# A change to a kernel

A Trainium2 kernel in Tile. Each change is traced through the code before it is run; then its result is given, and at the end why.

## The inputs

From the reference program:

~~~python
D_MODEL = 2048
BATCH = 1
SEQ = 256
DEPTH = 1
ATT_HEAD_DIM = 64
ATT_Q_HEADS = 16
ATT_KV_HEADS = 4
ATT_GROUP = ATT_Q_HEADS // ATT_KV_HEADS
WINDOW = 128
ATT_BLOCK = WINDOW
ATT_WIDTH = ATT_Q_HEADS * ATT_HEAD_DIM
KV_WIDTH = ATT_KV_HEADS * ATT_HEAD_DIM
POOL_WINDOWS = (2, 4, 8, 16)
POOL_GROUPS = len(POOL_WINDOWS)
POOL_WIDTH = D_MODEL // 2
POOL_GROUP_DIM = POOL_WIDTH // POOL_GROUPS
D_INNER = D_MODEL
SSM_HEAD_DIM = 64
SSM_HEADS = D_INNER // SSM_HEAD_DIM
SSM_GROUPS = 4
HEADS_PER_GROUP = SSM_HEADS // SSM_GROUPS
D_STATE = 128
CONV_K = 4
CHUNK = 128
CONV_CH = D_INNER + 2 * SSM_GROUPS * D_STATE
N_BRANCH = 3
D_FF = -(-8 * D_MODEL // (3 * 256)) * 256
EPS = 1e-6
IN_WIDTHS = (ATT_WIDTH, KV_WIDTH, KV_WIDTH, POOL_WIDTH, D_INNER, CONV_CH, SSM_HEADS, N_BRANCH * D_MODEL)
IN_COLS = sum(IN_WIDTHS)
kernel_name = 'hybrid_gated_swa_pool_ssd_block'
_drawn_inputs = setup_inputs
def setup_inputs(seed: int = 0) -> dict:
    key = jax.random.key(seed)
    ks = jax.random.split(key, 24)
    f32 = jnp.float32
    def nrm(k, shape, scale):
        return jax.random.normal(k, shape, f32) * scale
    dt0 = jnp.exp(jax.random.uniform(ks[6], (DEPTH, SSM_HEADS), f32, np.log(1e-3), np.log(1e-1)))
    dt_bias = dt0 + jnp.log(-jnp.expm1(-dt0))
    a_log = jnp.log(jax.random.uniform(ks[7], (DEPTH, SSM_HEADS), f32, 1.0, 16.0))
    return {
        'x': nrm(ks[0], (BATCH, SEQ, D_MODEL), 1.0),
        'ln1_w': 1.0 + nrm(ks[1], (DEPTH, D_MODEL), 0.05),
        'w_in': nrm(ks[2], (DEPTH, D_MODEL, IN_COLS), D_MODEL ** -0.5),
        'attn_sink': nrm(ks[3], (DEPTH, ATT_Q_HEADS), 0.5),
        'conv_w': nrm(ks[4], (DEPTH, CONV_K, CONV_CH), CONV_K ** -0.5),
        'conv_b': nrm(ks[5], (DEPTH, CONV_CH), 0.02),
        'dt_bias': dt_bias,
        'a_log': a_log,
        'd_skip': 1.0 + nrm(ks[8], (DEPTH, SSM_HEADS), 0.1),
        'ssm_norm_w': 1.0 + nrm(ks[9], (DEPTH, D_INNER), 0.05),
        'pool_w': nrm(ks[10], (DEPTH, POOL_GROUPS, POOL_GROUP_DIM, POOL_GROUP_DIM), POOL_GROUP_DIM ** -0.5),
        'pool_scale': 1.0 + nrm(ks[11], (DEPTH, POOL_WIDTH), 0.1),
        'w_attn_br': nrm(ks[12], (DEPTH, ATT_WIDTH, D_MODEL), ATT_WIDTH ** -0.5),
        'w_pool_br': nrm(ks[13], (DEPTH, POOL_WIDTH, D_MODEL), POOL_WIDTH ** -0.5),
        'w_ssm_br': nrm(ks[14], (DEPTH, D_INNER, D_MODEL), D_INNER ** -0.5),
        'w_out': nrm(ks[15], (DEPTH, D_MODEL, D_MODEL), D_MODEL ** -0.5),
        'ln2_w': 1.0 + nrm(ks[16], (DEPTH, D_MODEL), 0.05),
        'w_gate_up': nrm(ks[17], (DEPTH, D_MODEL, 2 * D_FF), D_MODEL ** -0.5),
        'w_down': nrm(ks[18], (DEPTH, D_FF, D_MODEL), D_FF ** -0.5),
        'final_w': 1.0 + nrm(ks[19], (D_MODEL,), 0.05),
    }
def setup_inputs(seed=0):
    import zlib
    import numpy as np
    out = dict(_drawn_inputs(seed))
    spreads = {}
    factors = {'attn_sink': 8.0, 'conv_b': 4.188}
    for name, (base, spread) in spreads.items():
        noise = np.random.default_rng([zlib.crc32(name.encode()), seed]).standard_normal(out[name].shape)
        drawn = base * np.exp(spread * noise) if base else spread * noise
        out[name] = __import__('jax').numpy.asarray(drawn.astype(out[name].dtype))
    for name, factor in factors.items():
        out[name] = (out[name] * factor).astype(out[name].dtype)
    return out
~~~

## The kernel

This version passes the check below. Parts that the changes do not touch are left out, as marked.

~~~python
from collections import deque
from contextlib import ExitStack
import numpy as np
import concourse.bass as bass
import concourse.tile as tile
from concourse import mybir
from concourse._compat import with_exitstack
F32 = mybir.dt.float32
F32R = mybir.dt.float32r
AF = mybir.ActivationFunctionType
ALU = mybir.AluOpType
AX = mybir.AxisListType
P = 128
D = 2048
SEQ = 256
T = SEQ // P
EPS = 1e-6
KD = D // P
HD = 64
KVH = 4
QG = 4
C_Q = 0
C_K = 1024
C_V = 1280
C_U = 1536
C_Z = 2560
C_XBC = 4608
C_DT = 7680
C_G = 7712
NB = 512
POOL_WINDOWS = (2, 4, 8, 16)
PADW = 16
SSM_HEADS = 32
GROUPS = 4
HPG = 8
DFF = 5632
FB = DFF // NB
SHARE = 1.4 / 1024
FF_PARTS = (range(0, 4), range(4, 8), range(8, FB))
NEG = -1e30
K_LE = 0
K_GT = 128
K_MC = 256
K_MP = 384
K_IV = 512
K_N = K_IV + 4 * PADW
def constants():
    c = np.zeros((P, K_N), np.float32)
    r = np.arange(P)
    c[:, K_LE:K_LE + P] = r[:, None] <= r[None, :]
    c[:, K_GT:K_GT + P] = r[:, None] > r[None, :]
    c[:, K_MC:K_MC + P] = np.where(r[None, :] > r[:, None], 0.0, NEG)
    c[:, K_MP:K_MP + P] = np.where(r[None, :] <= r[:, None], 0.0, NEG)
    for g, w in enumerate(POOL_WINDOWS):
        n = np.minimum(np.arange(PADW) + 1, w).astype(np.float32)
        c[:, K_IV + g * PADW:K_IV + (g + 1) * PADW] = np.float32(1.0) / n
    return np.concatenate([np.eye(P, dtype=np.float32), c], axis=1)
@with_exitstack
def hybrid_block(ctx: ExitStack, tc: tile.TileContext, ins, out):
    nc = tc.nc
    pe, dve, act, pool, sp = nc.tensor, nc.vector, nc.scalar, nc.gpsimd, nc.sync
    const = ctx.enter_context(tc.tile_pool(name="const", bufs=1))
    wpool = ctx.enter_context(tc.tile_pool(name="wpool", bufs=1))
    work = ctx.enter_context(tc.tile_pool(name="work", bufs=1))
    small = ctx.enter_context(tc.tile_pool(name="small", bufs=1))
    dram = ctx.enter_context(tc.tile_pool(name="dram", bufs=1, space=bass.MemoryType.DRAM))
    early_pool = ExitStack()
    early = early_pool.enter_context(tc.tile_pool(name="early", bufs=1))
    ps_acc = ctx.enter_context(tc.tile_pool(name="ps_acc", bufs=4, space=bass.MemoryType.PSUM))
    ps_tr = ctx.enter_context(tc.tile_pool(name="ps_tr", bufs=2, space=bass.MemoryType.PSUM))
    ps_sm = ctx.enter_context(tc.tile_pool(name="ps_sm", bufs=2, space=bass.MemoryType.PSUM))
    def k4(shape, dt=F32, name="k4"):
        return work.tile([P, *shape], dt, tag="k4", name=name, bufs=22)
    def k2(shape, dt=F32, name="k2", tag="k2", bufs=6):
        return work.tile([P, *shape], dt, tag=tag, name=name, bufs=bufs)
    def k1(shape, dt=F32, name="k1", tag="k1", bufs=6):
        return early.tile([P, *shape], dt, tag=tag, name=name, bufs=bufs)
    def tiny(shape, name, bufs=2):
        return small.tile([P, *shape], F32, tag=name, name=name, bufs=bufs)
    def acc():
        return ps_acc.tile([P, NB], F32, tag="acc", name="acc")
    def tr():
        return ps_tr.tile([P, NB], F32, tag="tr", name="tr")
    def sm():
        return ps_sm.tile([P, NB], F32, tag="sm", name="sm")
    def bc(ap, shape):
        while ap.ndim < len(shape):
            ap = ap.unsqueeze(ap.ndim)
        return ap.broadcast_to(shape)
    tasks = deque()
    spare = [0.0]
    def later(fn, cost=0.0):
        tasks.append((fn, cost))
    def pause(cost):
        tasks.append((lambda: None, cost))
    def side(share):
        spare[0] = min(spare[0] + share, 4.0)
        if tasks and spare[0] > 0:
            fn, cost = tasks.popleft()
            spare[0] -= cost
            fn()
    def finish_tasks():
        while tasks:
            tasks.popleft()[0]()
        spare[0] = 0.0
    def split(src, hi, lo, scale=None):
        if scale is None:
            a = act.copy(hi, src)
            b = dve.tensor_tensor(lo, src, hi.bitcast(F32), ALU.subtract)
        else:
            a = act.activation(hi, src, AF.Copy, scale=scale)
            b = dve.scalar_tensor_tensor(lo, src, scale, hi.bitcast(F32), ALU.mult, ALU.subtract)
        return a.ins, b.ins
    def weights(loads, shape, pieces=2):
        raw = wpool.tile([P, *shape], F32, tag="raw", name="raw", bufs=3)
        for to, src in loads:
            sp.dma_start(to(raw), src)
        n, cols = shape
        parts = []
        for h in range(pieces):
            a, b = h * (n // pieces), (h + 1) * (n // pieces)
            hi = wpool.tile([P, b - a, cols], F32R, tag="whi", name="whi", bufs=5)
            lo = wpool.tile([P, b - a, cols], F32R, tag="wlo", name="wlo", bufs=5)
            split(raw[:, a:b], hi, lo)
            parts.append((a, b, hi, lo))
        return parts
    def rows(w, k0, n, c0, cols):
        return w[k0 * P:(k0 + n) * P, c0:c0 + cols].rearrange("(k p) c -> p k c", p=P)
    def turned(w, k0, n, c0, cols):
        return [
            (b, w[(k0 + b) * P:(k0 + b + 4) * P, c0:c0 + cols].rearrange("(p k) c -> p k c", k=4))
            for b in range(0, n, 4)
        ]
    def turned_loads(w, k0, c0, cols):
        return lambda i, n: [
            ((lambda r, b=b: r[:, b:b + 4, :]), src) for b, src in turned(w, k0 + i, n, c0, cols)
        ]
    class Pairs:
        def __init__(self, n, name):
            self.t = [k4([2, 2, SEQ], F32R, name) for _ in range(n // 2)]
        def need(self, k):
            pass
        def both(self, k):
            return self.t[k // 2][:, k % 2].rearrange("p a s -> p (a s)")
        def hi(self, k):
            return self.t[k // 2][:, k % 2, 0, :]
        def lo(self, k):
            return self.t[k // 2][:, k % 2, 1, :]
    class Parts:
        def __init__(self, n, name):
            self.waiting = set()
            self.t = [
                (k4([4, SEQ], F32R, f"{name}_hi"), k4([4, SEQ], F32R, f"{name}_lo")) for _ in range(n // 4)
            ]
        def need(self, k):
            while k // 4 in self.waiting:
                tasks.popleft()[0]()
        def hi(self, k):
            return self.t[k // 4][0][:, k % 4, :]
        def lo(self, k):
            return self.t[k // 4][1][:, k % 4, :]
        def two(self, k):
            hi, lo = self.t[k // 4]
            return hi[:, k % 4:k % 4 + 2, :], lo[:, k % 4:k % 4 + 2, :]
    def three(o, xh, xl, yh, yl, first, last):
        pe.matmul(o, lhsT=xh, rhs=yh, start=first, stop=False)
        pe.matmul(o, lhsT=xh, rhs=yl, start=False, stop=False)
        pe.matmul(o, lhsT=xl, rhs=yh, start=False, stop=last)
    def tokens_block(a, nk, loads_of, cols, accs=None):
        accs = accs or [acc() for _ in range(T)]
        step = 8 if cols <= 256 else 4
        for i in range(0, nk, step):
            n = min(step, nk - i)
            a.need(i)
            pieces = weights(loads_of(i, n), [n, cols])
            for s, e, hi, lo in pieces:
                for t in range(T):
                    tok = slice(t * P, (t + 1) * P)
                    for j in range(e - s):
                        k = i + s + j
                        three(
                            accs[t][:, :cols], a.hi(k)[:, tok], a.lo(k)[:, tok], hi[:, j, :], lo[:, j, :],
                            k == 0, k == nk - 1,
                        )
                side((e - s) * cols * SHARE)
        return accs
    def plain_loads(w, k0, c0, cols):
        return lambda i, n: [(lambda r: r[:, :, :], rows(w, k0 + i, n, c0, cols))]
    def block_forms(a, pairs):
        out = {}
        def forms_of(p):
            y = k2([2, T, P], F32, "fy")
            for k in range(2):
                dve.tensor_tensor(
                    y[:, k].rearrange("p t s -> p (t s)"),
                    a.hi(2 * p + k).bitcast(F32), a.lo(2 * p + k).bitcast(F32), ALU.add,
                )
            f = k2([4, P], F32, "ff4")
            dve.tensor_tensor(f[:, 1], y[:, 0, 1], y[:, 1, 1], ALU.subtract)
            dve.tensor_tensor(f[:, 2], f[:, 1], y[:, 0, 0], ALU.subtract)
            dve.tensor_tensor(f[:, 0], f[:, 2], y[:, 1, 0], ALU.add)
            dve.tensor_tensor(f[:, 3], y[:, 0, 0], y[:, 0, 1], ALU.subtract)
            t = late.tile([P, 2, 4, P], F32R, tag="forms", name="forms", bufs=4)
            split(f, t[:, 0], t[:, 1])
            out[p] = t
        for p in pairs:
            later(lambda p=p: forms_of(p), 3.0)
        return out
    def block_loads(w, k, cols, moved):
        k0 = k // 4 * 4
        return [
            (
                (lambda r, j=j: r[:, 2 * j:2 * j + 2, :]),
                turned(w, k0, 4, c, NB)[0][1][:, k - k0:k - k0 + 2, :] if moved else rows(w, k, 2, c, NB),
            )
            for j, c in enumerate(cols)
        ]
    def block_weights(loads):
        raw = late.tile([P, 4, NB], F32, tag="sraw", name="sraw", bufs=1)
        for to, src in loads:
            sp.dma_start(to(raw), src)
        vu = late.tile([P, 2, NB], F32, tag="vu", name="vu", bufs=1)
        out = []
        def part(src):
            hi = wpool.tile([P, 2, NB], F32R, tag="whi", name="whi", bufs=5)
            lo = wpool.tile([P, 2, NB], F32R, tag="wlo", name="wlo", bufs=5)
            split(src, hi, lo)
            out.extend((hi[:, i], lo[:, i]) for i in range(2))
        part(raw[:, 0:2])
        dve.tensor_tensor(vu, raw[:, 0::3], raw[:, 2:3].broadcast_to([P, 2, NB]), ALU.add)
        part(vu)
        dve.tensor_tensor(raw[:, 2], vu[:, 0], raw[:, 3], ALU.add)
        dve.tensor_tensor(raw[:, 0], raw[:, 2], raw[:, 1], ALU.add)
        part(raw[:, 0::2])
        hi = late.tile([P, NB], F32R, tag="shi", name="shi", bufs=2)
        lo = late.tile([P, NB], F32R, tag="slo", name="slo", bufs=2)
        split(raw[:, 3], hi, lo)
        out.append((hi, lo))
        return out
    def two_blocks(a, forms, w, k0, cols, nk, moved=True):
        if forms is None:
            q2, q4, q3, q8 = tr(), tr(), sm(), sm()
            seven, s1, u2, u3, s5 = [], None, None, None, None
        else:
            q1, q7, q5, q6 = tr(), tr(), sm(), sm()
            q2, q4, q3, q8 = acc(), acc(), acc(), acc()
            seven = [0, 1]
        plain = list(range(len(seven), nk // 2))
        share = len(plain) // max(len(seven), 1)
        order = [] if seven else plain
        for i, p in enumerate(seven):
            order += [p] + plain[i * share:(i + 1) * share]
        for p in order:
            ka, kb = 2 * p, 2 * p + 1
            a.need(ka)
            if p in seven:
                while p not in forms:
                    tasks.popleft()[0]()
                f = forms[p]
                b11, b21, v, u, z, w_, b22 = block_weights(block_loads(w, k0 + ka, cols, moved))
                first, last = p == seven[0], p == seven[-1]
                tok = [slice(t * P, (t + 1) * P) for t in range(T)]
                def form(i):
                    return f[:, 0, i], f[:, 1, i]
                def tile_(k, t):
                    return a.hi(k)[:, tok[t]], a.lo(k)[:, tok[t]]
                for q, x, y, ends in (
                    (q1, tile_(ka, 0), b11, True),
                    (q7, form(3), u, True),
                    (q5, form(1), v, True),
                    (q6, form(2), w_, True),
                    (q2, tile_(kb, 0), b21, False),
                    (q4, tile_(kb, 1), z, False),
                    (q3, form(0), b22, False),
                ):
                    three(q, *x, *y, first, last and ends)
                if last:
                    s1, u2, u3, s5 = (k2([NB], F32, n) for n in ("s1", "u2", "u3", "s5"))
                    act.copy(s1, q1)
                    dve.tensor_tensor(u2, q6, s1, ALU.add)
                    dve.tensor_tensor(u3, q7, u2, ALU.add)
                    dve.tensor_tensor(s5, q5, u2, ALU.subtract)
                    dve.tensor_tensor(u2, q5, u3, ALU.subtract)
            else:
                for j, (_, _, hi, lo) in enumerate(weights(block_loads(w, k0 + ka, cols, moved), [4, NB])):
                    for t in range(T):
                        q = ((q2, q4), (q3, q8))[j][t]
                        for k in range(2):
                            xh, xl = a.hi(ka + k)[:, t * P:(t + 1) * P], a.lo(ka + k)[:, t * P:(t + 1) * P]
                            three(
                                q, xh, xl, hi[:, k], lo[:, k],
                                (q is q8 or not seven) and p == plain[0] and k == 0, p == plain[-1] and k == 1,
                            )
                    side(0.9 * 1024 * SHARE)
        return ((q2, s1), (q4, u3)), ((q3, s5), (q8, u2))
    def channels_piece(accs, a, k0, hi, lo):
        for j in range(hi.shape[1]):
            k = k0 + j
            for c in range(2):
                cols = slice(c * P, (c + 1) * P)
                pe.matmul(accs[c], lhsT=hi[:, j, cols], rhs=a.both(k), start=k == 0, stop=False)
                pe.matmul(accs[c][:, :SEQ], lhsT=lo[:, j, cols], rhs=a.hi(k), start=False, stop=k == KD - 1)
    def channels_sums(accs):
        sums = []
        for a_ in accs:
            s_ = k1([SEQ], F32, "cs", "cs", 3)
            act.copy(s_, a_[:, SEQ:])
            dve.tensor_tensor(s_, a_[:, :SEQ], s_, ALU.add)
            sums.append(s_)
        return sums
    def channels_block(a, loads_of):
        accs = [acc() for _ in range(2)]
        for i in range(0, KD, 8):
            for s, e, hi, lo in weights(loads_of(i), [8, 256]):
                channels_piece(accs, a, i + s, hi, lo)
                side((e - s) * 256 * SHARE)
        return channels_sums(accs)
    def plain_loads_c(w, c0):
        return lambda i: [(lambda r: r[:, :, :], rows(w, i, 8, c0, 256))]
    w_in = ins["w_in"][0]
    x_in = ins["x"][0].rearrange("(t p) c -> p t c", p=P)
    ones = const.tile([P, P], F32, name="ones")
    pool.memset(ones, 1.0)
    def keep_warm(n):
        p = sm()
        for _ in range(n):
            pe.matmul(p[:, :P], lhsT=ones, rhs=ones, start=True, stop=True)
    keep_warm(9)
    ident = const.tile([P, P], F32, name="ident")
    cst = early.tile([P, K_N], F32, name="cst")
    xs4 = [k4([T, NB], F32, "x") for _ in range(4)]
    vec = k2([2, P], F32, name="vec")
    r0 = 0
    VEC = {}
# ... lines 335 to 338 left out
    def vec_load(name):
        a, n = VEC[name]
        pool.dma_start(vec[a:a + n, 0, :], ins[name][0].rearrange("(a c) -> a c", c=P))
    act.dma_start(ident, ins["cst"][:, :P])
    ln1 = k2([P], F32, "ln1")
    act.dma_start(ln1[:KD, :], ins["ln1_w"][0].rearrange("(a c) -> a c", c=P))
    act.activation(tiny([1], "junk1"), ones[:, :1], AF.Square)
    vecs = const.tile([P, n_vec + 96], F32, name="vecs")
    vt = sm()
    ln1c = const.tile([P, KD], F32, name="ln1c")
    pe.transpose(vt[:, :KD], ln1[:KD, :], ident[:KD, :KD])
    dve.tensor_copy(ln1c, vt[:, :KD])
    def vcol(name, i):
        return vecs[:, VEC[name][0] + i:VEC[name][0] + i + 1]
    def convw(tap, i):
        c = n_vec + tap * 24 + i
        return vecs[:, c:c + 1]
    def rsqrt(ss, n, shape, name, more=EPS):
        v = tiny(shape, f"{name}_v", 1)
        r = tiny(shape, f"{name}_r", 1)
        q = tiny(shape, f"{name}_q", 1)
        dve.tensor_scalar(v, ss, 1.0 / n, more, ALU.mult, ALU.add)
        act.activation(r, v, AF.Sqrt)
        dve.reciprocal(r, r)
        dve.scalar_tensor_tensor(q, r, -0.5, r, ALU.mult, ALU.mult)
        dve.tensor_tensor(q, q, v, ALU.mult)
        dve.scalar_tensor_tensor(r, q, 1.5, r, ALU.add, ALU.mult)
        return r
    def transposed(block, k0, dst, scale=None):
        for kk in range(0, 4, 2):
            p = tr().rearrange("p (k s) -> p k s", k=2)
            for k in range(2):
                for t in range(T):
# ... lines 372 to 374 left out
            if scale is None:
                hi, lo = dst.two(k0 + kk)
                last = split(p, hi, lo)
            else:
                for k in range(2):
                    kt = k0 + kk + k
                    last = split(p[:, k, :], dst.hi(kt), dst.lo(kt), scale(kt))
        return last
    def turn(block, k0, dst, scale=None, queue=sp):
        mid = k4([4, T, P], F32, "mid")
        dst.waiting.add(k0 // 4)
        def move():
            for i in range(4):
                for j in range(4):
                    queue.dma_start(mid[32 * j:32 * j + 32, i], block[32 * i:32 * i + 32, :, j * P:(j + 1) * P])
        def parts():
            tt = k4([4, SEQ], F32, "tt")
            for t in range(T):
                dve.transpose(
                    tt.rearrange("p k (t i s) -> p t i k s", t=T, i=4)[:, t],
                    mid[:, :, t].rearrange("p i (c k) -> p i k c", k=4),
                )
            if scale is None:
                hi, lo = dst.t[k0 // 4]
                split(tt, hi, lo)
            else:
                for k in range(4):
                    split(tt[:, k, :], dst.hi(k0 + k), dst.lo(k0 + k), scale(k0 + k))
            dst.waiting.discard(k0 // 4)
        later(move)
        pause(5.0 if queue is sp else 7.0)
        later(parts, 3.8)
    h = Pairs(KD, "h")
    ss1 = tiny([T, 4], "ss1", 1)
    h_last = []
    def h_chunk(j):
        h_last[:] = transposed(xs4[j], 4 * j, h, lambda k: ln1c[:, k:k + 1])
    def x_squares(j):
        for t in range(T):
            junk = k2([NB], F32, "junk")
            if t:
                act.activation(junk, xs4[j][:, t, :], AF.Square, accum_out=ss1[:, t, j:j + 1])
            else:
                dve.scalar_tensor_tensor(
                    junk, xs4[j][:, t, :], 1.0, xs4[j][:, t, :], ALU.mult, ALU.mult, accum_out=ss1[:, t, j:j + 1]
                )
    le = cst[:, K_LE:K_LE + P]
    heads = const.tile([P, 3, SSM_HEADS], F32, name="heads")
    sink = const.tile([P, 16], F32, name="sink")
    nsink = const.tile([P, 16], F32, name="nsink")
    upto = const.tile([P, T, SSM_HEADS], F32, name="upto")
    upto_rows = dram.tile([T, SSM_HEADS, P], F32, name="upto_rows")
    rst = const.tile([P, SEQ], F32, name="rst")
# ... lines 428 to 434 left out
    norms = const.tile([P, 2, KD], F32, name="norms")
# ... lines 436 to 440 left out
    def vdt_loads(i, n):
        return [
            (lambda r: r[:, :, 0:256], rows(w_in, i, n, C_V, 256)),
            (lambda r: r[:, :, 256:288], rows(w_in, i, n, C_DT, 32)),
        ]
    vdt, kb = [acc() for _ in range(T)], [sm() for _ in range(2)]
    def vdt_piece(i, n):
        for s, e, hi, lo in weights(vdt_loads(i, n), [n, 288]):
            for t in range(T):
                tok = slice(t * P, (t + 1) * P)
                for j in range(e - s):
                    k = i + s + j
                    three(
                        vdt[t][:, :288], h.hi(k)[:, tok], h.lo(k)[:, tok], hi[:, j, :], lo[:, j, :],
                        k == 0, k == KD - 1,
                    )
    def k_piece(i):
        for s, e, hi, lo in weights([(lambda r: r[:, :, :], rows(w_in, i, 4, C_K, 256))], [4, 256], 1):
            channels_piece(kb, h, i, hi, lo)
# ... lines 460 to 483 left out
    v = early.tile([P, T, 256], F32, tag="v", name="v", bufs=1)
# ... lines 485 to 494 left out
    def times():
# ... lines 496 to 501 left out
        with tc.issue_after(first.ins):
            ea = const.tile([P, SSM_HEADS], F32, name="ea")
# ... lines 504 to 535 left out
    def vec_turn():
        vt2 = sm()
        pe.transpose(vt2[:, :n_vec], vec[:n_vec, 0, :], ident[:n_vec, :n_vec])
        pe.transpose(vt2[:, P:P + 96], vec[:96, 1, :], ident[:96, :96])
        dve.tensor_copy(vecs[:, :n_vec], vt2[:, :n_vec])
        dve.tensor_copy(vecs[:, n_vec:], vt2[:, P:P + 96])
# ... lines 542 to 559 left out
    def att_scores(j):
        for n in range(T):
# ... lines 562 to 564 left out
            S = k4([QG, w], F32, "S")
# ... lines 566 to 599 left out
    def att_turn(j, n):
        for s in range(n + 1):
            p = tr()
            for i in range(QG):
                pe.transpose(p[:, i * P:(i + 1) * P], att_s[j, n][:, i, s * P:(s + 1) * P], ident)
            pt = k2([QG, P], F32, "pt")
            (act.copy if s else dve.tensor_copy)(pt.rearrange("p a b -> p (a b)"), p)
            att_p[j, n, s] = pt.rearrange("p (i two) q -> p two i q", two=2)
    def att_values(j):
        o = sm()
        ov = o.rearrange("p (i s) -> p i s", i=2)
        for n in range(T):
# ... lines 612 to 620 left out
        hi, lo = att.two(2 * j)
# ... lines 622 to 629 left out
    def note():
        done[0] = 1
    later(note)
    def conv(a, ci, dst):
        x = k1([SEQ], F32, "cx", "cv", 4)
        c = k1([SEQ], F32, "cv", "cv", 4)
        dve.tensor_tensor(x, a[:, :SEQ], rst, ALU.mult)
        act.activation(c, x, AF.Identity, scale=convw(3, ci), bias=vcol("conv_b", ci))
        for tap in (2, 1, 0):
            d = 3 - tap
            dve.scalar_tensor_tensor(
                c[:, d:], x[:, :SEQ - d], convw(tap, ci), c[:, d:], ALU.mult, ALU.add
            )
        act.activation(dst, c, AF.Silu)
    BT, CT = [], []
    for b in range(4):
        for c, a in enumerate(channels_block(h, plain_loads_c(w_in, C_XBC + D + 256 * b))):
            d = k1([SEQ], F32, "bcT", "tk", 16)
            conv(a, 16 + 2 * b + c, d)
            (BT if b < 2 else CT).append(d)
    mix = {}
    def mix_rows(g):
        for c in range(T):
            mt = mix[c, g] = k4([HPG, P], F32, "mt")
            pool.dma_start(
                mt.rearrange("p a b -> p (a b)"),
                upto_rows[c, g * HPG:(g + 1) * HPG, :].rearrange("h l -> (h l)").partition_broadcast(P),
            )
    def mix_decays(c, g):
        mt = mix[c, g]
        for i in range(HPG):
            k = g * HPG + i
            act.activation(mt[:, i, :], mt[:, i, :], AF.Relu, scale=-1.0, bias=upto[:, c, k:k + 1])
        act.activation(mt, mt, AF.Exp, scale=-1.0)
    def mix_product(c, g):
        tok = slice(c * P, (c + 1) * P)
        p = sm()
        pe.matmul(p[:, :P], lhsT=BT[g][:, tok], rhs=CT[g][:, tok], start=True, stop=True)
        cb = k1([P], F32, "cb", "cb", 2)
        dve.tensor_tensor(cb, p[:, :P], le, ALU.mult)
        mt = mix[c, g]
        dve.tensor_tensor(mt, mt, cb.unsqueeze(1).broadcast_to([P, HPG, P]), ALU.mult)
    bnat = early.tile([P, GROUPS, P], F32, tag="bnat", name="bnat", bufs=1)
    def b_turn():
        p = tr()
        for g in range(GROUPS):
            pe.transpose(p[:, g * P:(g + 1) * P], BT[g][:, :P], ident)
        act.copy(bnat.rearrange("p a b -> p (a b)"), p)
# ... lines 678 to 680 left out
    def heads_of(ap):
        return ap.rearrange("p (h d) -> p h d", h=HPG)
    def ssd_turn(g, xT, rows_):
        src = xT.rearrange("p k (c j t) -> p c k j t", c=T, j=4)
        to = ys[g].rearrange("p c (k i s) -> p c k i s", k=4, i=4)
        for i in rows_:
            for j in range(4):
                dve.transpose(to[32 * j:32 * j + 32, :, :, i, :], src[32 * i:32 * i + 32, :, :, j, :])
    def ssd_x(c, g):
        yv = heads_of(ys[g][:, c, :])
        xdt = xdts[c, g] = k2([HPG, HD], F32, "xdt")
        dve.tensor_tensor(xdt, yv, bc(dt[:, c, g * HPG:(g + 1) * HPG], hv), ALU.mult)
        pool.tensor_tensor(yv, yv, bc(heads[:, 2, g * HPG:(g + 1) * HPG], hv), ALU.mult)
    def ssd_diag(c, g):
        p = sm()
        xdt, mt = xdts[c, g], mix[c, g]
        for i in range(HPG):
            pe.matmul(p[:, i * HD:(i + 1) * HD], lhsT=mt[:, i, :], rhs=xdt[:, i, :], start=True, stop=True)
        dve.tensor_tensor(ys[g][:, c, :], p, ys[g][:, c, :], ALU.add)
        if c == 0:
            dve.tensor_tensor(xdt, xdt, bc(dec[:, 1, g * HPG:(g + 1) * HPG], hv), ALU.mult)
    def ssd_state(g):
        p = sm()
        pe.matmul(p, lhsT=bnat[:, g, :], rhs=xdts[0, g].rearrange("p a b -> p (a b)"), start=True, stop=True)
        st = sts[g] = k2([NB], F32, "st")
        act.copy(st, p)
    def ssd_off(g):
        p = sm()
        pe.matmul(p, lhsT=CT[g][:, P:], rhs=sts[g], start=True, stop=True)
        off = k2([HPG, HD], F32, "off")
        dve.tensor_tensor(off, heads_of(p), bc(dec[:, 0, g * HPG:(g + 1) * HPG], hv), ALU.mult)
        yv = heads_of(ys[g][:, 1, :])
        pool.tensor_tensor(yv, yv, off, ALU.add)
    later(b_turn)
    for g in range(GROUPS):
        xT = k4([4, SEQ], F32, "xT")
        for b in range(2):
            for c, a in enumerate(channels_block(h, plain_loads_c(w_in, C_XBC + 512 * g + 256 * b))):
                conv(a, 4 * g + 2 * b + c, xT[:, 2 * b + c, :])
            spare[0] -= 3.4
        def start(g=g, xT=xT):
            ys.append(k4([T, NB], F32, "y"))
            ssd_turn(g, xT, (0, 1))
        later(lambda g=g: mix_rows(g))
        later(start, 2.7)
        later(lambda g=g: mix_decays(0, g))
        later(lambda g=g, xT=xT: ssd_turn(g, xT, (2, 3)), 2.7)
        later(lambda g=g: mix_product(0, g), 1.4)
        later(lambda g=g: (mix_decays(1, g), ssd_x(0, g)), 0.6)
        later(lambda g=g: (mix_product(1, g), ssd_x(1, g)), 2.0)
        later(lambda g=g: ssd_diag(0, g), 1.2)
        later(lambda g=g: (ssd_diag(1, g), ssd_state(g)), 0.6)
        later(lambda g=g: ssd_off(g), 0.6)
    m4 = []
    def gate(br, j):
        sg = k4([T, NB], F32, "sg")
        for t, a in enumerate(tokens_block(h, KD, plain_loads(w_in, 0, C_G + br * D + j * NB, NB), NB)):
            act.activation(sg[:, t, :], a, AF.Sigmoid, scale=rstd1[:, t:t + 1])
        return sg
    def two_gates(br, j):
        c0 = C_G + br * D + j * NB
        return [gate_of(sums) for sums in two_blocks(h, h_forms, w_in, 0, (c0, c0 + NB), KD, False)]
    def gate_of(sums):
        sg = k4([T, NB], F32, "sg")
        for t, (q, more) in enumerate(sums):
            dve.tensor_tensor(more, q, more, ALU.add)
            act.activation(sg[:, t, :], more, AF.Sigmoid, scale=rstd1[:, t:t + 1])
        return sg
    def branch(br, j, a_parts, w, sg, banks=None):
        if br == 0:
            m4.append(k4([T, NB], F32, "m"))
        nk = w.shape[0] // P
        for t, a in enumerate(tokens_block(a_parts, nk, plain_loads(w, 0, j * NB, NB), NB, banks)):
            if br == 0:
                dve.tensor_tensor(m4[j][:, t, :], a, sg[:, t, :], ALU.mult)
            else:
                dve.tensor_tensor(sg[:, t, :], a, sg[:, t, :], ALU.mult)
                pool.tensor_tensor(m4[j][:, t, :], m4[j][:, t, :], sg[:, t, :], ALU.add)
    def two_branches(j, sgs):
        for n, sums in enumerate(two_blocks(ssm, s_forms[0], ins["w_ssm_br"][0], 0, (j * NB, (j + 1) * NB), KD)):
            for t, (q, more) in enumerate(sums):
                dve.tensor_tensor(more, q, more, ALU.add)
                dve.tensor_tensor(more, more, sgs[n][:, t, :], ALU.mult)
                dve.tensor_tensor(m4[j + n][:, t, :], m4[j + n][:, t, :], more, ALU.add)
    for j in range(4):
        sg = gate(0, j)
        while not done[0]:
            tasks.popleft()[0]()
        branch(0, j, att, ins["w_attn_br"][0], sg)
    finish_tasks()
    po = Parts(8, "po")
    def pool_mix(pair):
        pw = ins["pool_w"][0].rearrange("g (c p) d -> p (g c) d", p=P)
        g0 = pair[0][0]
        w2 = weights([(lambda r: r[:, :, :], pw[:, 2 * g0:2 * g0 + 4])], [4, 256])
        for (g, mhi, mlo), (_, _, wh, wl) in zip(pair, w2):
            p = sm().rearrange("p (k s) -> p k s", k=2)
            for d in range(2):
                cols = slice(d * P, (d + 1) * P)
                for c in range(2):
                    three(p[:, d, :], wh[:, c, cols], wl[:, c, cols], mhi[:, c, :], mlo[:, c, :], c == 0, c == 1)
            for d in range(2):
                k = 2 * g + d
                split(p[:, d, :], po.hi(k), po.lo(k), vcol("pool_scale", k))
    pair = []
    for g, win in enumerate(POOL_WINDOWS):
        U = k4([2, PADW + SEQ], F32, "U")
        pool.memset(U[:, :, :PADW], 0.0)
        for c, a in enumerate(channels_block(h, plain_loads_c(w_in, C_U + 256 * g))):
            dve.tensor_tensor(U[:, c, PADW:], a[:, :SEQ], rst, ALU.mult)
        src, sh = U, 1
        while sh < win:
            s = k4([2, PADW + SEQ], F32, "Us")
            lo_ = 2 * sh - 1
            pool.tensor_tensor(s[:, :, lo_:], src[:, :, lo_:], src[:, :, lo_ - sh:PADW + SEQ - sh], ALU.add)
            src, sh = s, 2 * sh
        mx = k2([2, SEQ], F32, "mx")
        sv = src[:, :, PADW:]
        dve.scalar_tensor_tensor(mx, sv, 1.0 / win, U[:, :, PADW:], ALU.mult, ALU.subtract)
        fx = tiny([2, PADW], "fx")
        iv = cst[:, K_IV + g * PADW:K_IV + (g + 1) * PADW].unsqueeze(1).broadcast_to([P, 2, PADW])
        dve.tensor_tensor(fx, sv[:, :, :PADW], iv, ALU.mult)
        dve.tensor_tensor(mx[:, :, :PADW], fx, U[:, :, PADW:2 * PADW], ALU.subtract)
        hi, lo = k2([2, SEQ], F32R, "mx_hi"), k2([2, SEQ], F32R, "mx_lo")
        split(mx, hi, lo)
        pair.append((g, hi, lo))
        if g % 2:
            pause(9.0)
            later(lambda pair=pair: pool_mix(pair), 2.4)
            pair = []
    sg = gate(1, 0)
    finish_tasks()
    early_pool.close()
    late = ctx.enter_context(tc.tile_pool(name="late", bufs=1))
    h_forms = block_forms(h, (0, 1))
    branch(1, 0, po, ins["w_pool_br"][0], sg)
    sgs = two_gates(1, 1)
    branch(1, 1, po, ins["w_pool_br"][0], sgs[0], [tr(), tr()])
    branch(1, 2, po, ins["w_pool_br"][0], sgs[1], [sm(), sm()])
    ssg = tiny([T, GROUPS], "ssg", 1)
    ssm = Parts(KD, "ssm")
    s_forms = []
    def gated(g, accs):
        for t, a in enumerate(accs):
            sz = k2([NB], F32, "sz")
            act.activation(sz, a, AF.Silu, scale=rstd1[:, t:t + 1])
            dve.tensor_tensor(ys[g][:, t, :], ys[g][:, t, :], sz, ALU.mult)
            junk = k2([NB], F32, "junk")
            act.activation(junk, ys[g][:, t, :], AF.Square, accum_out=ssg[:, t, g:g + 1])
        def finish():
            rstd = rsqrt(ssg[:, :, g], NB, [T], "rsg")
            for t in range(T):
                dve.tensor_scalar(ys[g][:, t, :], ys[g][:, t, :], rstd[:, t:t + 1], None, ALU.mult)
        later(finish, 1.5)
        turn(ys[g], 4 * g, ssm, lambda k: norms[:, 0, k:k + 1], pool)
        if g == 0:
            s_forms.append(block_forms(ssm, (0, 1)))
    both = two_blocks(h, h_forms, w_in, 0, (C_G + D + 3 * NB, C_Z), KD, False)
    sg = gate_of(both[0])
    for q, more in both[1]:
        dve.tensor_tensor(more, q, more, ALU.add)
    gated(0, [more for _, more in both[1]])
    branch(1, 3, po, ins["w_pool_br"][0], sg, [tr(), tr()])
    for g in range(1, GROUPS):
        gated(g, tokens_block(h, KD, plain_loads(w_in, 0, C_Z + g * NB, NB), NB))
    sgs = two_gates(2, 0)
    finish_tasks()
    two_branches(0, sgs)
    sgs = two_gates(2, 2)
    mp = Parts(KD, "mp")
    for j in range(2):
        turn(m4[j], 4 * j, mp, queue=pool)
    two_branches(2, sgs)
    for j in range(2, 4):
        turn(m4[j], 4 * j, mp, queue=pool)
    x2 = []
    for j in range(4):
        xj = k4([T, NB], F32, "x2")
        pool.dma_start(xj, x_in[:, :, j * NB:(j + 1) * NB])
        x2.append(xj)
    ss2 = tiny([T, 4], "ss2", 1)
    x2p = Parts(KD, "x2p")
    forms = []
    def residual(j, accs):
        for t, a in enumerate(accs):
            dve.tensor_tensor(x2[j][:, t, :], a, x2[j][:, t, :], ALU.add)
            junk = k2([NB], F32, "junk")
            act.activation(junk, x2[j][:, t, :], AF.Square, accum_out=ss2[:, t, j:j + 1])
        turn(x2[j], 4 * j, x2p, lambda k: norms[:, 1, k:k + 1], pool)
        if j == 0:
            forms.append(block_forms(x2p, (0, 1)))
    w_out = ins["w_out"][0]
    for n, sums in enumerate(two_blocks(mp, None, w_out, 0, (0, NB), KD)):
        residual(n, [q for q, _ in sums])
    for j in range(2, 4):
        residual(j, tokens_block(mp, KD, turned_loads(w_out, 0, j * NB, NB), NB))
    ssum2 = tiny([T], "ssum2", 1)
    dve.tensor_reduce(ssum2, ss2, AX.X, ALU.add)
    rstd2 = rsqrt(ssum2, D, [T], "rs2")
    wgu, wd = ins["w_gate_up"][0], ins["w_down"][0]
    fw = []
    ss3 = tiny([T, 4], "ss3", 1)
    def down(j, c0, cols, i, accs):
        for t, a in enumerate(accs):
            x_ = x2[j][:, t, c0:c0 + cols]
            dve.tensor_tensor(x_, a[:, :cols], x_, ALU.add)
            if i is not None:
                junk = k2([cols], F32, "junk")
                act.activation(junk, x_, AF.Square, accum_out=ss3[:, t, i:i + 1])
                for c in range(c0, c0 + cols, 256):
                    dve.tensor_tensor(
                        x2[j][:, t, c:c + 256], x2[j][:, t, c:c + 256], fw[(j * NB + c) // 256], ALU.mult
                    )
    for some in FF_PARTS:
        f = Parts(4 * len(some), "f")
        for i, b in enumerate(some):
            a_ = k4([T, NB], F32, "ff")
            gates, ups = two_blocks(x2p, forms[0], wgu, 0, (b * NB, DFF + b * NB), KD)
            for t, (q, more) in enumerate(gates):
                dve.tensor_tensor(more, q, more, ALU.add)
                act.activation(a_[:, t, :], more, AF.Silu, scale=rstd2[:, t:t + 1])
            if b == FB - 1:
                act.activation(tiny([1], "junk1"), a_[:, 1, :1], AF.Square)
                act.activation(tiny([1], "junk1"), rstd2[:, :1], AF.Sqrt)
            for t, (q, more) in enumerate(ups):
                dve.tensor_tensor(more, q, more, ALU.add)
                dve.scalar_tensor_tensor(
                    a_[:, t, :], more, rstd2[:, t:t + 1], a_[:, t, :], ALU.mult, ALU.mult
                )
            turn(a_, 4 * i, f)
            if i == 0:
                f_forms = block_forms(f, (0, 1))
        k0, nk = 4 * some[0], 4 * len(some)
        last = some[-1] == FB - 1
        if last:
            for i in range(2):
                fw4 = k4([4, 256], F32, "fw")
                sp.dma_start(
                    fw4.rearrange("p a c -> p (a c)"),
                    ins["final_w"][i * 1024:(i + 1) * 1024].partition_broadcast(P),
                )
                fw.extend(fw4[:, c, :] for c in range(4))
        for j in (0,) if last else (0, 2):
            sums = two_blocks(f, f_forms, wd, k0, (j * NB, (j + 1) * NB), nk)
            for n in range(2):
                for q, more in sums[n]:
                    dve.tensor_tensor(more, q, more, ALU.add)
            for n in range(2):
                down(j + n, 0, NB, j + n if last else None, [more for _, more in sums[n]])
    down(2, 0, NB, 2, tokens_block(f, nk, turned_loads(wd, k0, 2 * NB, NB), NB, [tr(), tr()]))
    down(3, 0, 256, 3, tokens_block(f, nk, turned_loads(wd, k0, 3 * NB, 256), 256, [sm(), sm()]))
    wl = []
    for i in range(0, nk, 8):
        n = min(8, nk - i)
        raw = wpool.tile([P, n, 256], F32, tag="raw", name="raw", bufs=3)
        for b, src in turned(wd, k0 + i, n, 3 * NB + 256, 256):
            sp.dma_start(raw[:, b:b + 4, :], src)
        for b in range(0, n, 4):
            hi, lo = k4([4, 256], F32R, "wl_hi"), k4([4, 256], F32R, "wl_lo")
            split(raw[:, b:b + 4], hi, lo)
            wl.append((hi, lo))
    part = tiny([T], "part", 1)
    dve.tensor_reduce(part, ss3, AX.X, ALU.add)
    dve.tensor_scalar(part, part, 1.0 / D, EPS, ALU.mult, ALU.add)
    halves = tiny([T], "halves", 1)
    dve.tensor_scalar(halves, part, -0.5, None, ALU.mult)
    out_v = out[0].rearrange("(t p) c -> p t c", p=P)
    for t in range(T):
        tok = slice(t * P, (t + 1) * P)
        o = acc()[:, :256]
        for k in range(nk):
            hi, lo = wl[k // 4]
            three(o, f.hi(k)[:, tok], f.lo(k)[:, tok], hi[:, k % 4, :], lo[:, k % 4, :], k == 0, k == nk - 1)
        x_ = x2[3][:, t, 256:]
        dve.tensor_tensor(x_, o, x_, ALU.add)
        junk = k2([256], F32, "junk")
        ss = tiny([1], "ss_last")
        dve.scalar_tensor_tensor(junk, x_, 1.0, x_, ALU.mult, ALU.mult, accum_out=ss)
        rstd, more = tiny([1], "rs3_r"), part[:, t:t + 1]
        act.activation(rstd, ss, AF.Sqrt, scale=1.0 / D, bias=more)
        half, q = tiny([1], "rs3_v"), tiny([1], "rs3_q")
        dve.tensor_scalar(half, ss, -0.5 / D, halves[:, t:t + 1], ALU.mult, ALU.add)
# ... lines 963 to 969 left out
        for j in range(3):
            if j == 1:
                act.mul(x2[j][:, t, :], x2[j][:, t, :], rstd)
                act.dma_start(out_v[:, t, j * NB:(j + 1) * NB], x2[j][:, t, :])
            else:
                dve.tensor_scalar(x2[j][:, t, :], x2[j][:, t, :], rstd, None, ALU.mult)
                sp.dma_start(out_v[:, t, j * NB:(j + 1) * NB], x2[j][:, t, :])
_INS = [
    "x", "ln1_w", "w_in", "attn_sink", "conv_w", "conv_b", "dt_bias", "a_log", "d_skip", "ssm_norm_w",
    "pool_w", "pool_scale", "w_attn_br", "w_pool_br", "w_ssm_br", "w_out", "ln2_w", "w_gate_up", "w_down",
    "final_w",
]
def kernel(**inputs):
    import concourse.bacc as bacc
    from concourse.bass_utils import run_bass_kernel_spmd
    nc = bacc.Bacc("TRN2", target_bir_lowering=False, num_devices=1)
    arrays, aps = {}, {}
    given = {name: np.ascontiguousarray(inputs[name]) for name in _INS}
    given["cst"] = constants()
    for name, a in given.items():
        arrays[f"in_{name}_dram"] = a
        aps[name] = nc.dram_tensor(f"in_{name}_dram", a.shape, mybir.dt.from_np(a.dtype), kind="ExternalInput").ap()
    out = nc.dram_tensor("out_0_dram", (1, SEQ, D), F32, kind="ExternalOutput").ap()
# ... lines 993 to 997 left out
~~~

## The check

Each version is built for the chip and then run in the instruction-level simulator with its race detector on. The run must end, and the outputs must be finite and agree with the reference within bounds. A version can fail by a data race, a semaphore race, a deadlock, NaN or inf, wrong values, a read of memory that it has not written, or a refusal by the build. The simulator fills memory that was never written with NaN and refuses most reads of bytes that still belong to an earlier tile. Tile gives a tile its slot at its first write; tiles of one tag take their slots in the order in which the code first writes them, while other ready work may be reordered; a deadlock over slots is found when the kernel is built. The race detector takes semaphore waits and drains, with what follows from them, as order. Queue order serves between TensorE's matmuls and transposes, except in the row-tile case below; on another engine it does not order a compute instruction's write after an earlier compute instruction's read, whatever the distance. It also counts as data races, when nothing orders them, two engines on one PSUM bank and 32-partition quadrant, reads included; two matmuls from different row tiles of one tiling mode into one bank and quadrant; and two Pool instructions in which different Q7 cores both read or both write the same 16 partitions, the cores being counted from each operand's start partition. A wait on an engine's compute instruction covers its earlier compute instructions. Most reads of SBUF or PSUM bytes last written under another tensor's name are refused, padding included.

## Change 1, to the kernel above

~~~diff
--- before.py
+++ after.py
@@ -237,14 +237,13 @@
         split(raw[:, 3], hi, lo)
         out.append((hi, lo))
         return out
-    def two_blocks(a, forms, w, k0, cols, nk, moved=True):
+    def two_blocks(a, forms, w, k0, cols, nk, moved=True, seven=(0, 1)):
         if forms is None:
             q2, q4, q3, q8 = tr(), tr(), sm(), sm()
             seven, s1, u2, u3, s5 = [], None, None, None, None
         else:
             q1, q7, q5, q6 = tr(), tr(), sm(), sm()
             q2, q4, q3, q8 = acc(), acc(), acc(), acc()
-            seven = [0, 1]
         plain = list(range(len(seven), nk // 2))
         share = len(plain) // max(len(seven), 1)
         order = [] if seven else plain
@@ -813,10 +812,15 @@
     early_pool.close()
     late = ctx.enter_context(tc.tile_pool(name="late", bufs=1))
     h_forms = block_forms(h, (0, 1))
+    po_forms = block_forms(po, (0,))
     branch(1, 0, po, ins["w_pool_br"][0], sg)
     sgs = two_gates(1, 1)
-    branch(1, 1, po, ins["w_pool_br"][0], sgs[0], [tr(), tr()])
-    branch(1, 2, po, ins["w_pool_br"][0], sgs[1], [sm(), sm()])
+    w_po = ins["w_pool_br"][0]
+    for n, sums in enumerate(two_blocks(po, po_forms, w_po, 0, (NB, 2 * NB), 8, False, (0,))):
+        for t, (q, more) in enumerate(sums):
+            dve.tensor_tensor(more, q, more, ALU.add)
+            dve.tensor_tensor(more, more, sgs[n][:, t, :], ALU.mult)
+            pool.tensor_tensor(m4[1 + n][:, t, :], m4[1 + n][:, t, :], more, ALU.add)
     ssg = tiny([T, GROUPS], "ssg", 1)
     ssm = Parts(KD, "ssm")
     s_forms = []
@@ -841,8 +845,12 @@
         dve.tensor_tensor(more, q, more, ALU.add)
     gated(0, [more for _, more in both[1]])
     branch(1, 3, po, ins["w_pool_br"][0], sg, [tr(), tr()])
-    for g in range(1, GROUPS):
-        gated(g, tokens_block(h, KD, plain_loads(w_in, 0, C_Z + g * NB, NB), NB))
+    both = two_blocks(h, h_forms, w_in, 0, (C_Z + NB, C_Z + 2 * NB), KD, False, (0,))
+    for n, sums in enumerate(both):
+        for q, more in sums:
+            dve.tensor_tensor(more, q, more, ALU.add)
+        gated(1 + n, [more for _, more in sums])
+    gated(3, tokens_block(h, KD, plain_loads(w_in, 0, C_Z + 3 * NB, NB), NB, [tr(), tr()]))
     sgs = two_gates(2, 0)
     finish_tasks()
     two_branches(0, sgs)
~~~

### Trace

1. The diff, hunk by hunk.
   - `two_blocks` gains `seven=(0, 1)` as a parameter and loses the local list.
   - `po_forms = block_forms(po, (0,))` adds one task and one tile of tag `forms` (bufs=4).
   - The pool branches 1 and 2 become one `two_blocks(po, ..., 8, False, (0,))`. It uses eight PSUM banks and four `k2` tiles, and updates `m4[1]` and `m4[2]`.
   - The z blocks 1 and 2 become one `two_blocks(h, ..., (0,))`, followed by `gated(1)` and `gated(2)` back to back. `gated(3)` takes `[tr(), tr()]`. The timing of the tasks that `side` pops changes, and these tasks use tag `k4` (bufs=22).

2. Loop order with `seven=(0,)`. For nk=8, `plain=[1,2,3]`, share is 3 and order is 0,1,2,3. For nk=16, order is 0..7. At p=0 `first` and `last` are both true. q1, q7, q5, q6 get start and stop; q2, q4, q3 get start only. At p=1, k=0, `(q is q8 or not seven)` starts q8 alone, and the others accumulate. The last p stops all four. Each bank holds one group, so no `first_mm` clears another group's bits. Existing callers get a tuple in place of the list, used only by index, `in`, `len` and truth. This closes.

3. Values for po. `po` is written by `pool_mix` in plain row order, and `moved=False` selects `rows(w, k, 2, c, NB)`, as `plain_loads` did. Columns (NB, 2*NB) match the gates of `two_gates(1, 1)` and `m4[1 + n]`. The Pool add reads only SBUF (`m4`, `more`), so the rule that GpSimd has no PSUM access is kept. `finish_tasks()` comes before the forms task, so po is written before it is read.

4. Do five `forms` tiles fit four slots? Code order is h0, h1, po0, s0, s1. po0 is last read by the po `two_blocks`, whose matmuls come before the ssm form tasks. Slots come from a free pool, so s1 can take po0's slot. This closes.

5. `k2` (6 slots). s1, u2, u3, s5 are four. `forms_of`, run from `side`, adds fy and ff4, making six; the next fy takes the finished fy's slot. `gated` adds sz and junk, again six. PSUM: no task of this phase takes a bank, and first writes run q1, q7, q5, q6, q2, q4, q3, q8, matching the calls. This closes.

6. `k4` (22 slots), at the end of the z phase. `h` holds 8 until `two_gates(2, 2)`. `m4` holds 4. `ssm` grows to 8. `sgs` of `two_gates(2, 0)` holds 2. Without scratch that is exactly 22. `parts` needs `tt` alive while it first writes `hi` and `lo`. Question: does the last turn's `parts` come before `gate_of` writes the two sg tiles? That depends on `spare`, so the queue is run by hand.

7. Start of the late phase: spare 0, queue hf0, hf1, pf0 (3.0 each). `branch(1,0)` has four sides of 1.4: hf0 gives -1.6, then -0.2, then hf1 gives -1.8, then -0.4. `two_gates(1,1)` has twelve sides of 1.26: pf0 runs at the first, leaving -2.14, then spare rises to the cap of 4. Spare stays 4 through the next two `two_blocks`. `gated(0)` queues finish0 1.5, move0 0, pause 7, parts0 3.8, sf0 3, sf1 3. `branch(1,3)`: finish0 gives 2.5; move0 leaves 3.9; the pause gives -3; then -1.6.

8. The new z pair has 7 plain p, so 14 sides of 1.26. Side 2 runs parts0 (0.92 to -2.88). Side 5 runs sf0 (0.90 to -2.10). Side 7 runs sf1 (0.42 to -2.58). After side 7 the queue is empty, and spare reaches 4. Only then do `gated(1)` and `gated(2)` queue eight tasks.

9. `gated(3)`'s `tokens_block` has 8 sides of 1.4. Finish1 leaves 2.5; move1 leaves 3.9; the pause leaves -3; then -1.6, -0.2; parts1 at 1.2 leaves -2.6; -1.2; finish2 at 0.2 leaves -1.3. The queue is now move2, pause, parts2, finish3, move3, pause, parts3.

10. `two_gates(2, 0)` has 12 sides of 1.26: -0.04; 1.22 runs move2; 2.48 runs the pause, leaving -4.52; -3.26; -2.0; -0.74; 0.52 runs parts2, leaving -3.28; -2.02; -0.76; 0.50 runs finish3, leaving -1.0; 0.26 runs move3; 1.52 runs the pause, leaving -5.48. The block ends with parts3 still queued. `gate_of` then writes both sg tiles, and `finish_tasks()` runs parts3 after them.

11. Slots at parts3: h 8, m4 4, ssm groups 0 to 2 make 6, sg 2, mid 1. That is 21, with ys[3] released after its DMAs. `tt` makes 22. After the transposes mid is released, giving 21. `dst.hi(12)` takes the 22nd. `dst.lo(12)` needs a 23rd. `tt` is released only after the splits, and those need `lo`.

12. Can another tile be released? The sg tiles are read in `two_branches(0, sgs)` after sums whose p=6 and p=7 read ssm tiles 12 to 15, the ones that parts3 writes. h is read by `two_gates(2, 2)`. Its accumulators come after those of `two_branches(0)` in tag `acc`, and those four banks are held until the same sums end. m4 is updated later still. po, sg of branch 3 and ys are already gone. Tag order forbids `tt`, `hi`, `lo` ahead of the sg tiles. The cycle is closed.

13. Does this count contradict the version before? There z1, z2, z3 each had 8 sides, with `gated` between them. After z3 spare is about -2.4, with only group 3 queued. In `two_gates(2, 0)`, finish3 runs at side 2, move3 at 4, the pause at 5 and parts3 at side 9 (0.44), before `gate_of`. Then the peak is 8+4+6+3=21, and after it the two sg tiles fill exactly 22. The count agrees with bufs=22. Its two near-zero sums (z1 side 6, z3 side 2) do not push parts3 past side 12.

14. Remaining places: `gated(3)` on `tr` banks reads PSUM with ACT as before, and q1 and q7 were read at p=0 of the z pair. Lines left out in `weights` and `transposed` do not touch this count. Products and indices were sound in steps 2 and 3, so wrong values are not met first. The only fault is the slot cycle in tag `k4`. It follows from code order on every schedule and should be found when the kernel is built, as a deadlock.

Verdict before the run: it deadlocks (chance of passing: 5 in 100).

### Result

The version deadlocked.

~~~text
DeadlockException: Deadlock detected!
Tile ssm_lo_5074 (needed by I-6455, InstTensorScalarPtr from kernel.py::112) is waiting for a slot of tag 'k4' of pool 'work' (bufs=22); all of that tag's slots are held by h_110, h_111, h_112, h_113, h_114, h_115, h_116, h_117, m_2864, m_3188, m_3492, m_3706, sg_6441, sg_6446, ssm_hi_5067, ssm_hi_5069, ssm_hi_5071, ssm_hi_5073, ssm_lo_5068, ssm_lo_5070, ssm_lo_5072, tt_6451.
Tile sraw_6946 (needed by I-6947, InstDMACopy from kernel.py::221) is waiting for a slot of tag 'sraw' (without tag= or offset=, a tile's tag is its name) of pool 'late' (bufs=1); all of that tag's slots are held by sraw_6797.
Tile whi_6806 (needed by I-6808, InstTensorCopy from kernel.py::108) is waiting for a slot of tag 'whi' (without tag= or offset=, a tile's tag is its name) of pool 'wpool' (bufs=5); all of that tag's slots are held by whi_6710, whi_6714, whi_6745, whi_6749, whi_6801.
Tile acc_6793 (needed by I-6832, InstMatmult from kernel.py::166) is waiting for a slot of tag 'acc' (without tag= or offset=, a tile's tag is its name) of pool 'ps_acc' (bufs=4); all of that tag's slots are held by acc_6466, acc_6467, acc_6468, acc_6469.
Tile raw_6999 (needed by I-7000, InstDMACopy from kernel.py::117) is waiting for a slot of tag 'raw' (without tag= or offset=, a tile's tag is its name) of pool 'wpool' (bufs=3); all of that tag's slots are held by raw_6841, raw_6876, raw_6911.
If the tiles on a line above must be live at the same time, raise bufs= for their tag or give some of them another tag.
  line 1001, in kernel: with tile.TileContext(nc) as tc:
~~~

## Trying a fix

Steps 10 to 12 found it: `sg_6441` and `sg_6446` are taken before `tt_6451`, and `ssm_lo_5074` is the 23rd tile for 22 slots of `k4`; the other waits follow. The repair must drain the queue before `two_gates(2, 0)` writes its gates, keeping both new pairs.

~~~diff
--- before.py
+++ after.py
@@ -852,6 +852,6 @@
         gated(1 + n, [more for _, more in sums])
     gated(3, tokens_block(h, KD, plain_loads(w_in, 0, C_Z + 3 * NB, NB), NB, [tr(), tr()]))
+    finish_tasks()
     sgs = two_gates(2, 0)
-    finish_tasks()
     two_branches(0, sgs)
     sgs = two_gates(2, 2)
~~~

Group 3's `parts` now comes first: `h` 8, `m4` 4, six older ssm tiles, `tt`, `hi` and `lo` make 21. Once `tt` goes, 20 remain and the two gates make 22. No later task is pending until `mp`, by when `spare` is back at 4. The remaining risk is a race or an error bound in the two new pairs, which the deadlock may have hidden; the printed accesses suggest neither. Chance of passing: 88 in 100.

The patched version passed the check.

The pass confirms that running `finish_tasks()` before the gates breaks the cycle, and that both merged pairs meet the bounds; the patched version was not run on a chip. It cures the fault and keeps the whole change, but gives up interleaving, in code order, the six of the seven queued tasks that `side` popped inside `two_gates(2, 0)`. "The repair must drain the queue" is too strong: a 23rd slot, if memory allows, would also break this cycle. A drain just before `gate_of` would keep more interleaving.

## Why change 1 failed

The rule is in the message: a tile whose tag has every slot held waits for a release, and no holder here can be released first. Before the change, no dependency put the last `parts` ahead of the two gate tiles. The count in `spare` did: the loop over single z blocks queued the turns of groups 1 and 2 while z blocks were still to run. Only group 3's tasks were then left for `two_gates(2, 0)`, and `side` popped them all before its gates.

On a chip. The build stops while the instructions are being ordered, so no program exists and nothing reaches a chip.

The trace in hindsight. Steps 7 to 12 decided it; their `spare` sums and the slot count recount correctly. Step 13 has one false number, "Its two near-zero sums (z1 side 6, z3 side 2)". There are three, since z3 side 7 also comes to about 0.0. Whichever way each falls, z3 ends near -2.4 and `parts` of group 3 runs at side 9, so the conclusion stands. Step 14 speaks of lines left out in `weights`, but that function is printed whole; nothing rests on this. Step 2 says that `seven` is used only by index, `in`, `len` and truth; `enumerate(seven)` also iterates over it, which a tuple allows too. The message shows no wait on tags `forms` or `k2`, which agrees with steps 4 and 5. The patched version ran the merged blocks and passed, which agrees with steps 2 and 3. No deciding step rested on left-out lines.

To carry over. When a change merges or moves blocks that call `side` around deferred tasks, replay `spare` and the queue up to the next tiles of the shared tag. Then count that tag's slots at each first write, scratch tiles such as `tt` included, and take a holder as released only where its last use does not itself wait for the new tile.
